# Two-layer hybrid block: attention with SSD, then mLSTM, plus decode

A Trainium2 kernel in Tile, and a series of changes to it. Each change is traced through the code, then its result is given.

The kernel runs 1024 prompt tokens and 8 decode tokens through two layers, the first with attention and a chunked SSD scan, the second with an mLSTM over eight heads. Projections split each fp32 operand into a high and a low part, and `mm3` accumulates three matmuls per term in PSUM. `Weights` streams weight blocks through the three `raw` slots, prefetching one block ahead, while large activations rotate through 15 `S` slots, 16 `X` slots and smaller pools. Side work such as attention units, SSD steps and normalisation pieces sits in deques whose closures are called between matmul groups, so the order of those calls fixes the code order. Tile derives the semaphores from that order and releases a slot once every access to its tile is done.

## The inputs

The reference program's inputs, by name, type and shape:

~~~text
x_prompt: float32 [1, 1024, 1024]
x_sample: float32 [8, 1, 1024]
cache_attn_k: float32 [1, 8, 1024, 8, 64]
cache_attn_v: float32 [1, 8, 1024, 8, 64]
state_ssd_conv: float32 [1, 8, 3, 1536]
state_ssd: float32 [1, 8, 16, 64, 128]
state_mlstm_conv: float32 [1, 8, 3, 4096]
state_mlstm_c: float32 [1, 8, 8, 256, 256]
state_mlstm_n: float32 [1, 8, 8, 256]
state_mlstm_m: float32 [1, 8, 8]
norm_w: float32 [2, 1024]
final_norm_w: float32 [1024]
w_in_even: float32 [1, 1024, 4624]
w_out_even: float32 [1, 1536, 1024]
ssd_conv_w: float32 [1, 4, 1536]
ssd_conv_b: float32 [1, 1536]
ssd_dt_bias: float32 [1, 16]
ssd_a_log: float32 [1, 16]
ssd_d: float32 [1, 16]
ssd_norm_w: float32 [1, 1024]
w_in_odd: float32 [1, 1024, 10256]
w_out_odd: float32 [1, 2048, 1024]
mlstm_conv_w: float32 [1, 4, 4096]
mlstm_conv_b: float32 [1, 4096]
mlstm_igate_b: float32 [1, 8]
mlstm_fgate_b: float32 [1, 8]
mlstm_norm_w: float32 [1, 2048]
~~~

## The kernel

This version passes the check below. Parts that the changes do not touch are left out, as marked.

~~~python
from collections import deque
from contextlib import ExitStack
import concourse.bass as bass
from concourse import mybir
F32 = mybir.dt.float32
F32R = mybir.dt.float32r
AF = mybir.ActivationFunctionType
ALU = mybir.AluOpType
AX = mybir.AxisListType
PSUM = bass.MemoryType.PSUM
DRAM = bass.MemoryType.DRAM
T = 1032
NP = 1024
NS = 8
CH = 344
W1 = 388
VC = 258
KB = 3
SLABS0 = 15
SLABS1 = 15
PS_MM = 3
EPS = 1e-6
PIECES = ((0, 256), (256, 256), (512, 520))
LOG1P = [1.0, 1.0 / 3, 1.0 / 5, 1.0 / 7, 1.0 / 9, 1.0 / 11, 1.0 / 13, 1.0 / 15]
def body(ctx, tc, I, O):
    nc = tc.nc
    V, A, G, PE = nc.vector, nc.scalar, nc.gpsimd, nc.tensor
# ... lines 28 to 30 left out
    def pool(name, bufs=1, stack=ctx, **kw):
        return stack.enter_context(tc.tile_pool(name=name, bufs=bufs, **kw))
    gcst = pool("gcst")
    smg = pool("smg", 2)
    xpool = pool("xpool", 16)
    rawp = pool("rawp", 3)
    tmpp = pool("tmpp", 4)
    ps = pool("ps", 4, space=PSUM)
    dr = pool("dr", 1, space=DRAM)
    cur = {}
    def scope(tag, slabs):
        st = ctx.enter_context(ExitStack())
        cur["stack"] = st
        cur["cst"] = pool("cst" + tag, 1, st)
        cur["sm"] = pool("sm" + tag, 2, st)
        cur["slab"] = pool("slab" + tag, slabs, st)
        return st
    def S(name, dt=F32):
        return cur["slab"].tile([128, 1040], dt, tag="S", name=name)
    def XS(name, dt=F32R):
        return xpool.tile([128, 1040], dt, tag="X", name=name)
    def EP(name, dt=F32):
        return cur["ep"].tile([128, 1040], dt, tag="E", name=name)
    def SM(name, shape, bufs=2, dt=F32):
        return cur["sm"].tile(shape, dt, tag=name, name=name, bufs=bufs)
    def R(name, shape, bufs=2):
        return SM(name, shape, bufs, F32R)
    def MM(name="mm"):
        return ps.tile([128, 512], F32, tag="mm", name=name, bufs=PS_MM)
    def X(name="ax"):
        return ps.tile([128, 512], F32, tag="ax", name=name, bufs=8 - PS_MM)
    def TMP(name="tmp"):
        return tmpp.tile([128, 520], F32, tag="tmp", name=name)
    def D(name, shape):
        return dr.tile(shape, F32, name=name)
    def C(name, shape, src=None, p=None):
        t = (p or cur["cst"]).tile(shape, F32, name=name)
        if src is not None:
            load(t, src)
        return t
    def split(hi, lo, src, eng=V):
        A.copy(hi, src)
        eng.tensor_tensor(lo, src, hi.bitcast(F32), sub)
    def raw_load(src, n):
        raw = rawp.tile([128, 1040], F32, tag="raw", name="raw")
        load(raw[:, :n], src)
        return raw
    def wsplit(src, n, th, tl, eng=V, raw=None):
        raw = raw_load(src, n) if raw is None else raw
        split(th[:, :n], tl[:, :n], raw[:, :n], eng)
        return th, tl
    def mm3(out, terms, side=()):
        n = 3 * len(terms)
        i = 0
        side = deque(side)
        every = len(terms) // (len(side) + 1)
        for j, (ah, al, bh, bl) in enumerate(terms):
            if side and j and j % every == 0:
                side.popleft()()
            for l, r in ((ah, bh), (ah, bl), (al, bh)):
                PE.matmul(out, l, r, start=i == 0, stop=i == n - 1)
                i += 1
    class Weights:
        def __init__(self, srcs, engs=(V,), first=()):
            self.engs = deque(engs)
            self.first = deque(first)
            self.srcs = deque(srcs)
            self.raws = deque()
            self.ready = deque()
        def load(self, ahead=1):
            while len(self.raws) < min(ahead, len(self.srcs)):
                self.raws.append(raw_load(*self.srcs[len(self.raws)]))
        def fetch(self):
            if self.srcs:
                self.load()
                src, n = self.srcs.popleft()
                p = cur["w"]
                th = p.tile([128, 1024], F32R, tag="wh", name="wh")
                tl = p.tile([128, 1024], F32R, tag="wl", name="wl")
                eng = self.first.popleft() if self.first else self.engs[0]
                self.ready.append(wsplit(src, n, th, tl, eng, self.raws.popleft()))
                self.engs.rotate(-1)
                self.load()
        def next(self, ahead=1):
            while len(self.ready) <= ahead and self.srcs:
                self.fetch()
            return self.ready.popleft()
    def proj_c(w, xh, xl, c, side=()):
        p = MM("pf")
        cs = slice(c * CH, (c + 1) * CH)
        terms = []
        for k in range(8):
            ws = slice(k * 128, (k + 1) * 128)
            terms.append((w[0][:, ws], w[1][:, ws], xh[k][:, cs], xl[k][:, cs]))
        mm3(p[:, :CH], terms, side)
        return p
    layer0 = scope("0", SLABS0)
    xs0 = []
    def x_load(c0, n):
        kk = 1024 // min(n, 512)
        tiles = [S(f"x{c0}").rearrange("p (j t) -> p j t", j=kk)[:, :, :n] if n == 520 else S(f"x{c0}")[:, : kk * n].rearrange("p (j t) -> p j t", j=kk) for _ in range(8 // kk)]
        for j, t in enumerate(tiles):
            load(t, I["xT"][:, j * kk : j * kk + kk, c0 : c0 + n])
        xs0.append(lambda k: tiles[k // kk][:, k % kk])
    x_load(*PIECES[0])
    ident = C("ident", [128, 128], I["ident"], gcst)
    normw = C("normw", [128, 2, 8], I["normw"], gcst)
    ones = C("ones", [128, 128], None, gcst)
# ... lines 139 to 141 left out
    def blocks(n):
        w = 65 if n == 260 else 128
        return w, [(o, min(w, n - o)) for o in range(0, n, w)]
    def stat_r(accs, n, scale, post):
        p = X("pst")
        r = smg.tile([128, 8], F32, tag="str", name="str")
        w, bl = blocks(n)
        for j, (o, m) in enumerate(bl):
            for i, acc in enumerate(accs):
                PE.matmul(p[:m, j : j + 1], acc[:, o : o + m], ones[:, 0:1], start=i == 0, stop=i == len(accs) - 1)
# ... lines 152 to 160 left out
    def r_bcast(r, n):
        out = []
        for j, (o, m) in enumerate(blocks(n)[1]):
# ... lines 164 to 166 left out
            dg = smg.tile([128, 128], F32, tag="dg", name="dg")
            V.tensor_scalar(dg[:m, :m], ident[:m, :m], r[:m, j : j + 1], None, mult)
            PE.matmul(p[:, o % 512 : o % 512 + m], ones[:m, :], dg[:m, :m], start=True, stop=True)
        return out
    def hsum(acc, src, first, dve=False):
        q = acc if first else TMP("sq")[:, : src.shape[-1]]
        if dve:
            V.tensor_tensor(q, src, src, mult)
        else:
            A.activation(q, src, AF.Square)
        if not first:
            V.tensor_tensor(acc, acc, q, add)
    def scaled(t, src, wcol, pbs):
        for o, w, p in pbs:
            V.scalar_tensor_tensor(t[:, o : o + w], src[:, o : o + w], wcol, p[:, :w], mult, mult)
    def sink(src, wcol, pbs, hi, lo, eng=V, xs=None):
        scaled(src, src, wcol, pbs)
        split(hi, lo, src, eng)
        if xs is not None:
            split(xs[:, 0:8], xs[:, 8:16], src[:, 512:520])
    def pairs(tiles):
        return lambda k, c0, w: tiles[k // 2][:, (k % 2) * 520 + c0 : (k % 2) * 520 + c0 + w]
    def gate_c(w, xh, xl, c, dst, side=()):
        p = proj_c(w, xh, xl, c, side)
        th = TMP("gth")
        A.copy(dst, p[:, :CH])
        A.activation(th[:, :CH], p[:, :CH], AF.Tanh, scale=0.5)
        V.scalar_tensor_tensor(dst, th[:, :CH], 1.0, dst, add, mult)
    def conv_c(w, xh, xl, c, raw, samp, side=()):
        p = proj_c(w, xh, xl, c, side)
        if c < 2:
            A.copy(raw[:, 3 + c * CH : 3 + (c + 1) * CH], p[:, :CH])
        else:
            A.copy(raw[:, 3 + 2 * CH : 3 + NP], p[:, : CH - 8])
            A.copy(samp, p[:, CH - 8 : CH])
    def conv_taps(raw, o, w4, b1, tail):
        A.activation(o[:, :NP], raw[:, 0:NP], AF.Identity, bias=b1, scale=w4[:, 0:1])
        for j in range(1, 4):
            V.scalar_tensor_tensor(o[:, :NP], raw[:, j : j + NP], w4[:, j : j + 1], o[:, :NP], mult, add)
        G.tensor_scalar(tail, raw[:, NP : NP + 3], 1.0, None, mult)
    def conv_act(raw, o):
        A.activation(raw[:, :NP], o[:, :NP], AF.Tanh)
        V.scalar_tensor_tensor(o[:, :NP], raw[:, :NP], 1.0, o[:, :NP], add, mult)
    def conv_raw(raw=None):
        raw = S("craw") if raw is None else raw
        G.memset(raw[:, 0:3], 0.0)
        return raw
# ... lines 214 to 216 left out
        def wb(j):
            return w[:, :, j : j + 1].broadcast_to([128, n, 8])
# ... lines 219 to 227 left out
    def conv_sample_act(t, y):
        A.activation(t, y, AF.Tanh)
        V.scalar_tensor_tensor(t, t, 1.0, y, add, mult)
        return t
# ... lines 232 to 254 left out
    def w1_fetch(g, j):
        th = w1p.tile([128, 2 * W1], F32R, tag="w1h", name="w1h")
        tl = w1p.tile([128, 2 * W1], F32R, tag="w1l", name="w1l")
        return wsplit(I["w1"][g, j], 2 * W1, th, tl, (V, G)[j % 2])
# ... lines 259 to 261 left out
    def bpump(n):
        for _ in range(n):
            if bg:
                bg.popleft()()
# ... lines 266 to 279 left out
        def stat():
            box["r"] = stat_r(box["acc"], n, 1.0 / 1024, 1.0)
        def bcast():
            box["p"] = r_bcast(box["r"], n)
        def out(k):
            sink(xs0[i](k), normw[:, 0, k : k + 1], box["p"], xh[k][:, cs], xl[k][:, cs], (V, G)[k % 2])
# ... lines 286 to 322 left out
    def pump(n=1):
        for _ in range(n):
            if side:
                side.popleft()()
# ... lines 327 to 329 left out
    def att_load(g):
        vv = vt[g][:, :1024].rearrange("p (b f) -> p b f", b=8)
        store(vcd[g].rearrange("(b p) f -> p b f", p=128), vv)
        store(O["av"].rearrange("(b p) f -> p b f", p=128)[:, :, g * 128 : g * 128 + 128], vv)
        vc[g] = S("vc")
        load(vc[g][:, :1024].rearrange("p (b q) -> p b q", b=2), vcd[g].rearrange("(b p r) f -> p b (r f)", b=2, r=4))
# ... lines 336 to 343 left out
    def att_a(u, g, b, j):
# ... lines 345 to 357 left out
        for h in range(2):
            P = u["P"][kind][h][:, x * 256 : x * 256 + n]
# ... lines 360 to 383 left out
    def att_b(u, g, b, j):
# ... lines 385 to 390 left out
        for h in range(2):
            P = u["P"][kind][h][:, x * 256 : x * 256 + n]
# ... lines 393 to 395 left out
        PT = TMP("PT")
# ... lines 397 to 432 left out
    attq.extend((3, f) for f in units[-1][1])
    def att_pump(n, limit):
        for _ in range(n):
            if attq and attq[0][0] < limit:
                attq.popleft()[1]()
# ... lines 438 to 469 left out
    def qk_T(g, b, qk):
        c0 = b * 128
        pt = X("pqk")
        for j in range(2):
            PE.transpose(pt[:, j * 128 : j * 128 + 128], qk[:, 2 * j : 2 * j + 2, :].rearrange("p a b -> p (a b)"), ident)
        A.activation(qT[g][:, c0 : c0 + 128], pt[:, 0:128], AF.Copy, scale=-0.125)
        V.tensor_copy(kT[g][:, c0 : c0 + 128], pt[:, 128:256])
    for g in range(4):
        while len(w1r) < 4:
            w1r.append(w1_fetch(*w1q.popleft()))
        wp = [w1r.popleft() for _ in range(4)]
        qT[g], kT[g], vt[g] = S("qT"), S("kT"), S("vt")
        prev = None
        for b in range(9):
            qk = qkv_block(g, b, wp, [lambda: att_pump(2, g)] * 1)
            if prev is not None:
                qk_T(g, b - 1, prev)
            prev = qk
            if b == 7 and w1q:
                w1r.append(w1_fetch(*w1q.popleft()))
            att_pump(2, g)
            if g == 0 and b < 4:
                bpump((10, 16, 10, 0)[b])
        att_load(g)
    w1stack.close()
    wstack0 = ctx.enter_context(ExitStack())
    cur["w"] = pool("wp0", 2, wstack0)
    cur["ep"] = pool("ep0", 3, wstack0)
    eap = pool("eap", 2, wstack0)
    wq0 = Weights([(I["wf"][f], 1024) for f in range(24)])
    dtb = C("dtb", [128, 16], I["dtb"].partition_broadcast(128))
    alog = C("alog", [128, 16], I["alog"].partition_broadcast(128))
    dtf = dtr.rearrange("p a b -> p (a b)")
    dta = C("dta", [128, 9, 16])
    dtaf = dta.rearrange("p a b -> p (a b)")
    acum = C("acum", [128, 128])
    nacum = C("nacum", [128, 128])
    wl = C("wl", [128, 128])
    dec = C("dec", [128, 128])
    acd = D("acd", [128, 128])
    def dt_prep():
        V.tensor_tensor(dtr, dtr, dtb.unsqueeze(1).broadcast_to([128, 9, 16]), add)
        softplus_neg(dtf, 144, False)
        A.activation(alog, alog, AF.Exp)
        V.tensor_scalar(alog, alog, -1.0, None, mult)
        V.tensor_tensor(dta, dtr, alog.unsqueeze(1).broadcast_to([128, 9, 16]), mult)
        pac = X("pac")
        PE.matmul(pac[:, 0:128], tri, dtaf[:, 0:128], start=True, stop=True)
        PE.matmul(pac[:, 128:256], ones, dtaf[:, 0:128], start=True, stop=True)
        PE.matmul(pac[:, 256:384], dtaf[:, 0:128], tri, start=True, stop=True)
        V.tensor_copy(acum, pac[:, 0:128])
        V.tensor_scalar(nacum, acum, -1.0, None, mult)
        V.tensor_tensor(wl, pac[:, 128:256], acum, sub)
        A.activation(wl, wl, AF.Exp)
        V.tensor_tensor(wl, wl, dtf[:, 0:128], mult)
        A.activation(dec, pac[:, 128:256], AF.Exp)
        act_sb = smg.tile([128, 128], F32, tag="dg", name="act_sb")
        V.tensor_copy(act_sb, pac[:, 256:384])
        store(acd, act_sb)
    decm = C("decm", [128, 129], I["decm"])
    q_b = C("q_b", [128, 64])
    k_b = C("k_b", [128, 64])
    v_b = C("v_b", [128, 64])
    dsc = C("dsc", [128, 129])
    dao = C("dao", [128, 66])
    attd = D("attd", [8, 512])
    asamp = C("asamp", [128, 4, 8])
    def dec_prep():
        for t, src in ((q_b, qd), (k_b, kd), (v_b, vd)):
            for hf in range(2):
                load(t[hf * 64 : hf * 64 + 64], src.rearrange("b (h d) -> (b h) d", d=64))
    def dec_k(j):
        t = EP("dk")
        load(t[:, :1024], I["ck"][:, j * 1024 : j * 1024 + 1024])
        tv = t[:, :1024].rearrange("p (a b) -> p a b", b=64)
        G.tensor_tensor(tv, tv, q_b.unsqueeze(1).broadcast_to([128, 16, 64]), mult)
        V.reduce_sum(dsc[:, j * 16 : j * 16 + 16], tv, AX.X)
    def dec_soft():
        t = SM("dnk", [128, 64], 1)
        V.tensor_tensor(t, q_b, k_b, mult)
        V.reduce_sum(dsc[:, 128:129], t, AX.X)
        V.scalar_tensor_tensor(dsc, dsc, 0.125, decm, mult, add)
        V.reduce_max(dao[:, 65:66], dsc, AX.X)
        nm_ = SM("dnm", [128, 1], 1)
        V.tensor_scalar(nm_, dao[:, 65:66], -1.0, None, mult)
        A.activation(dsc, dsc, AF.Exp, bias=nm_, accum_out=dao[:, 64:65])
    def dec_v(j):
        t = EP("dv")
        load(t[:, :1024], I["cv"][:, j * 1024 : j * 1024 + 1024])
        tv = t[:, :1024].rearrange("p (a b) -> p a b", b=128)
        G.tensor_tensor(tv, tv, dsc[:, 0:128].unsqueeze(1).broadcast_to([128, 8, 128]), mult)
        V.reduce_sum(dao[:, j * 8 : j * 8 + 8], tv, AX.X)
    def dec_fin():
        V.scalar_tensor_tensor(dao[:, 0:64], v_b, dsc[:, 128:129], dao[:, 0:64], mult, add)
        o2 = SM("do2", [64, 66], 1)
        load(o2, dao[64:128])
        e = SM("de", [64, 4], 1)
        V.tensor_tensor(e[:, 0:1], dao[0:64, 65:66], o2[:, 65:66], mx)
        V.tensor_tensor(e[:, 1:2], dao[0:64, 65:66], e[:, 0:1], sub)
        V.tensor_tensor(e[:, 2:3], o2[:, 65:66], e[:, 0:1], sub)
        A.activation(e[:, 1:3], e[:, 1:3], AF.Exp)
        V.tensor_scalar(o2[:, 0:65], o2[:, 0:65], e[:, 2:3], None, mult)
        V.scalar_tensor_tensor(o2[:, 0:65], dao[0:64, 0:65], e[:, 1:2], o2[:, 0:65], mult, add)
        V.reciprocal(e[:, 3:4], o2[:, 64:65])
        V.tensor_scalar(o2[:, 0:64], o2[:, 0:64], e[:, 3:4], None, mult)
        store(attd.rearrange("b (h d) -> (b h) d", d=64), o2[:, 0:64])
        o3 = TMP("do3")[:8, :512]
        load(o3, attd)
        att_state["o3"] = o3
    def dec_fin2():
        o3 = att_state["o3"]
        p = X("pda")
        for g in range(4):
            PE.transpose(p[:, g * 8 : g * 8 + 8], o3[:, g * 128 : g * 128 + 128], ident[:8, :8])
        V.tensor_copy(asamp.rearrange("p a b -> p (a b)"), p[:, 0:32])
    dq = deque([dec_prep])
    dq.extend(lambda j=j: dec_k(j) for j in range(8))
    dq.append(dec_soft)
    dq.extend(lambda j=j: dec_v(j) for j in range(8))
    dq.append(dec_fin)
    def rest():
        pass
    def dpump(n):
        for _ in range(n):
            if dq:
                dq.popleft()()
    scs = C("scs", [128, 12, 3, 8], I["scs"])
    xbs = C("xbs", [128, 12, 8])
    cvo = C("cvo", [128, 12, 3])
    xbc = []
    later = deque()
    for f in range(12):
        w = wq0.next()
        raw = conv_raw()
        o = S("cout")
        for c in range(3):
            conv_c(w, xh, xl, c, raw, xbs[:, f])
            if c == 1 and later:
                later.popleft()()
            if f < 6:
                att_pump(3, 4)
            if f > 3:
                dpump(1)
        conv_taps(raw, o, scw[:, f], scb[:, f : f + 1], cvo[:, f])
        later.append(lambda raw=raw, o=o: conv_act(raw, o))
        xbc.append(o)
        if f == 5:
            att_pump(80, 4)
        if f == 7:
            dt_prep()
    later.popleft()()
    xy, bc = xbc[:8], xbc[8:]
    store(O["sconv"], cvo)
    st = C("ssdst", [128, 1040])
    ssd_state = {}
    def ssd_prep(c, g):
        tok = slice(c * 128, c * 128 + 128)
        g0 = c * 16 + g * 8
        E = EP("sE")[:, :1024]
        load(E, acd[g0 : g0 + 8, :].rearrange("h i -> (h i)").partition_broadcast(128))
        Ev = E.rearrange("p (h i) -> p h i", h=8)
        Bt, Ct = bc[g], bc[2 + g]
        ea = None
        if c > 0:
            ea = eap.tile([128, 520], F32, tag="ea", name="ea")[:, :512]
            for u in range(2):
                src = acd[g0 : g0 + 8, :].rearrange("(j u) i -> u j i", u=2)[u]
                load(ea[u * 64 : u * 64 + 64].rearrange("p (j i) -> p j i", j=4), src.partition_broadcast(64))
        G.affine_select(Ev, Ev, [[0, 8], [1, 128]], ALU.is_ge, -1e30, base=0, channel_multiplier=-1)
        for h in range(8):
            A.activation(Ev[:, h], Ev[:, h], AF.Exp, bias=nacum[:, g0 + h : g0 + h + 1])
        if c > 0:
            A.activation(ea, ea, AF.Exp)
        pc = X("pcb")
        PE.matmul(pc[:, 0:128], Bt[:, tok], Ct[:, tok], start=True, stop=True)
        PE.transpose(pc[:, 128:256], Bt[:, tok], ident)
        V.tensor_tensor(Ev, Ev, pc[:, 0:128].unsqueeze(1).broadcast_to([128, 8, 128]), mult)
        bt = SM("sbt", [128, 128])
        A.copy(bt, pc[:, 128:256])
        px = X("pxt")
        for j in range(4):
            PE.transpose(px[:, j * 128 : j * 128 + 128], xy[4 * g + j][:, tok], ident)
        xx = S("sx")
        gi = slice(g0, g0 + 8)
        xd = xx[:, 0:512].rearrange("p (h d) -> p h d", h=8)
        xw = xx[:, 512:1024].rearrange("p (h d) -> p h d", h=8)
        pxv = px.rearrange("p (h d) -> p h d", h=8)
        V.tensor_tensor(xd, pxv, dtf[:, gi].unsqueeze(2).broadcast_to([128, 8, 64]), mult)
        V.tensor_tensor(xw, pxv, wl[:, gi].unsqueeze(2).broadcast_to([128, 8, 64]), mult)
        ssd_state[c, g] = (Ev, ea, bt, xx, xd)
    def ssd_main(c, g):
        tok = slice(c * 128, c * 128 + 128)
        gi = slice(c * 16 + g * 8, c * 16 + g * 8 + 8)
        Ev, ea, bt, xx, xd = ssd_state.pop((c, g))
        py = X("py")
        for j in range(4):
            for hh in range(2):
                h = 2 * j + hh
                o = py[hh * 64 : hh * 64 + 64, j * 128 : j * 128 + 128]
                PE.matmul(o, xd[:, h], Ev[:, h], start=True, stop=True)
        if c > 0:
            pi = X("pi")
            for j in range(4):
                PE.matmul(pi[:, j * 128 : j * 128 + 128], st[:, g * 512 + j * 128 : g * 512 + j * 128 + 128], bc[2 + g][:, tok], start=True, stop=True)
        pl = X("psl")
        PE.matmul(pl, bt, xx[:, 512:1024], start=True, stop=True)
        sg = st[:, g * 512 : g * 512 + 512]
        if c > 0:
            V.tensor_tensor(ea, pi, ea, mult)
        if c == 0:
            V.tensor_copy(sg, pl)
        else:
            sv = sg.rearrange("p (h d) -> p h d", h=8)
            V.tensor_tensor(sv, sv, dec[:, gi].unsqueeze(2).broadcast_to([128, 8, 64]), mult)
            V.tensor_tensor(sg, sg, pl, add)
        for j in range(4):
            f = 4 * g + j
            V.scalar_tensor_tensor(xy[f][:, tok], xy[f][:, tok], dsk[:, f : f + 1], py[:, j * 128 : j * 128 + 128], mult, add)
            if c > 0:
                G.tensor_tensor(xy[f][:, tok], xy[f][:, tok], ea[:, j * 128 : j * 128 + 128], add)
    x_b = C("x_b", [128, 64])
    y_b = C("y_b", [128, 64])
    BC_b = C("BC_b", [128, 256])
    B_b, C_b = BC_b[:, 0:128], BC_b[:, 128:256]
    dsc2 = C("dsc2", [128, 4])
    sxd = D("sxd", [64, 128])
    sdd = D("sdd", [8, 32])
    syd = D("syd", [8, 1024])
    def dss_prep():
        t = conv_sample_act(*conv_sample_taps(xbs, scs, scw, scb, 12, O["sconvs"]))
        p = X("pss")
        tb = SM("dst5", [128, 96], 1)
        for a0, a1 in ((0, 8), (8, 10), (10, 12)):
            V.tensor_copy(tb[:, a0 * 8 : a1 * 8].rearrange("p (b a) -> p b a", b=8), t[:, a0:a1, :].rearrange("p a b -> p b a"))
        PE.transpose(p[:64, 0:128], tb[:, 0:64], ident)
        for j in range(2):
            PE.transpose(p[:16, 128 + j * 128 : 256 + j * 128], tb[:, 64 + 16 * j : 80 + 16 * j], ident)
        t2 = smg.tile([128, 128], F32, tag="dg", name="dst2")[:64]
        V.tensor_copy(t2, p[:64, 0:128])
# ... lines 709 to 737 left out
    def dss_fin():
        V.scalar_tensor_tensor(y_b, x_b, dsc2[:, 2:3], y_b, mult, add)
        store(syd.rearrange("b (h d) -> (b h) d", d=64), y_b)
    def dss_load():
        o3 = rawp.tile([128, 1040], F32, tag="raw", name="so3")[:8, :1024]
        load(o3, syd)
        att_state["o3"] = o3
    def dss_fin2():
        o3 = att_state["o3"]
        p = X("psy")
        for f in range(8):
            PE.transpose(p[:, f * 8 : f * 8 + 8], o3[:, f * 128 : f * 128 + 128], ident[:8, :8])
        for f in range(8):
            V.tensor_copy(xy[f][:, NP:T], p[:, f * 8 : f * 8 + 8])
# ... lines 752 to 757 left out
    def mix_y(hv, alloc):
# ... lines 759 to 762 left out
        def zload(f):
            z = eap.tile([128, 520], F32, tag="ea", name="zl")
            load(z[:, :n], zd[f, :, c0 : c0 + n])
            zs.append(z)
# ... lines 767 to 776 left out
        def stat():
            box["r"] = stat_r([box["acc"]], n, 0.25 / 1024, 0.5)
        def bcast():
            box["p"] = r_bcast(box["r"], n)
        def out(k):
            if k % 2 == 0:
                for u in range(2):
                    yop[hv][u].append(alloc(k // 2, u))
            hi, lo = (pairs(yop[hv][u])(k, 0, n) for u in range(2))
            sink(xy[k][:, c0 : c0 + n], snw[:, k : k + 1], box["p"], hi, lo)
# ... lines 787 to 789 left out
    def mix_att(hv, src, ps_):
        n = 520 if hv else 512
        for p in ps_:
            for u in range(2):
                aop[hv][u].append(XS("ao"))
            r, hi, lo = (t.rearrange("p (j t) -> p j t", j=2)[:, :, :n] for t in (src(p), aop[hv][0][p], aop[hv][1][p]))
            split(hi, lo, r)
    def out_f(wq, nk, ops, hv, res, dst, done=None):
        n = 520 if hv else 512
        r = TMP("res")
        load(r[:, :n], res)
        if dst is None:
            dst = r
        pieces = ((0, 264, MM("po")), (264, 256, X("po"))) if hv else ((0, 512, MM("po")),)
        def mms(i, wt, piece):
            c0, m, p = piece
            w, o = wt
            ah, al = (ops[hv][u](i, c0, m) for u in range(2))
            ws = slice(o, o + 128)
            for q, (wt, at) in enumerate(((w[0], ah), (w[0], al), (w[1], ah))):
                PE.matmul(p[:, :m], wt[:, ws], at, start=i == 0 and q == 0, stop=i == nk - 1 and q == 2)
        def evac(piece):
            c0, m, p = piece
            V.tensor_tensor(dst[:, c0 : c0 + m], p[:, :m], r[:, c0 : c0 + m], add)
        if done is None:
            for i in range(nk):
                wt = wq(i)
                for piece in pieces:
                    mms(i, wt, piece)
            for piece in pieces:
                evac(piece)
        else:
            wts = [wq(i) for i in range(nk)]
            steps = deque()
            for piece in pieces:
                for i in range(nk):
                    mms(i, wts[i], piece)
                    if steps and i in ((7, 11) if nk == 16 else (4, 10)):
                        steps.popleft()()
                evac(piece)
                new = done(dst, piece[0], piece[1])
                steps.extendleft(new[1::-1])
                steps.extend(new[2:])
            while steps:
                steps.popleft()()
        return dst[:, :n]
    def wstream(wts):
        st_ = {"n": 0}
        def get(i):
            if st_["n"] % 8 == 0:
                st_["w"] = wts.next()
            o = (st_["n"] % 8) * 128
            st_["n"] += 1
            return st_["w"], o
        return get
    sq = deque((c, g) for c in range(8) for g in range(2))
    pend = deque()
    def ssd_a():
        if sq:
            k = sq.popleft()
            ssd_prep(*k)
            pend.append(k)
    def ssd_b():
        if len(pend) > 1 or (pend and not sq):
            ssd_main(*pend.popleft())
    def ssd_pump(n=1):
        for _ in range(n):
            ssd_a()
            ssd_b()
    wqo = Weights([(I["wo0"][j], 1024) for _ in range(2) for j in range(12)], (G,))
    gA = []
    ssd_pump(1)
    for f in range(12):
        w = wq0.next()
        if f == 1:
            dec_fin2()
        if f == 8:
            ssd_pump(20)
            while pend:
                ssd_main(*pend.popleft())
            store(O["ssd"], st[:, :1024])
            mix_y(0, lambda k, u: S("mh", F32R) if u == 0 or k == 0 else EP("ml", F32R))
        if f == 11:
            wqo.fetch()
        for c in range(3):
            t = TMP("gz")
            c0 = c * CH
            if f >= 8:
                a = TMP("al")
                n = min(CH, NP - c0)
                load(a[:, :n], ad[f - 8, :, c0 : c0 + n])
                if c == 2:
                    G.tensor_scalar(a[:, n:CH], asamp[:, f - 8], 1.0, None, mult)
            own = f < 8 and (c < 2 or f < 2)
            gate_c(w, xh, xl, c, t[:, :CH], [ssd_a] if own else ())
            if f < 8:
                store(zd[f][:, c0 : c0 + CH], t[:, :CH])
                if own:
                    ssd_b()
                if c == 2 and f < 7 or f == 0 and c == 1 or f == 7 and c != 1:
                    dpump(1)
                continue
            if c == 2:
                dpump(1)
            if f % 2 == 0 and c == 0:
                gA.append(S("gA"))
# ... lines 896 to 904 left out
    bpump(40)
    mix_att(0, lambda p: gA[p], (0, 1))
    def operand(hv, u):
        def f(i, c0, w):
            if i < 8:
                return pairs(yop[hv][u])(i, c0, w)
            return pairs(aop[hv][u])(i - 8, c0, w)
        return f
    xsm = gcst.tile([128, 8, 16], F32R, name="xsm")
    hacc = st
    xh1, xl1 = [], []
    def xn1_piece(c0, n, accs, src):
        box = {}
        def stat():
            box["r"] = stat_r(accs, n, 1.0 / 1024, 1.0)
        def bcast():
            box["p"] = r_bcast(box["r"], n)
        def out(k):
            if c0 == 0:
                xh1.append(XS(f"yh{k}"))
                xl1.append(XS(f"yl{k}"))
            hi, lo = (t[k][:, c0 : c0 + n] for t in (xh1, xl1))
            x = src(k)
            scaled(x, x, normw[:, 1, k : k + 1], box["p"])
            split(hi, lo, x, G if c0 and k % 2 else V)
            if c0 + n == T:
                split(xsm[:, k, 0:8], xsm[:, k, 8:16], x[:, n - 8 : n])
        return [stat, bcast] + [lambda k=k: out(k) for k in range(8)]
    def xn1_tail(dst, o, n):
        store(h1d[7][:, 512 + o : 512 + o + n], dst[:, o : o + n])
        sq = TMP("sq")[:, :n]
        A.activation(sq, dst[:, o : o + n], AF.Square)
        return xn1_piece(512 + o, n, [hacc[:, 520 + o : 520 + o + n], sq], lambda k: pairs(h1)(k, o, n))
    def h1_reload(k):
        t = eap.tile([128, 520], F32, tag="ea", name="h1r")[:, :512]
        load(t, h1d[k][:, 0:512])
        return t
    def attB(p):
        r = rawp.tile([128, 1040], F32, tag="raw", name="atB")
        load(r.rearrange("p (j t) -> p j t", j=2), zd[8 + 2 * p : 10 + 2 * p, :, 512:T].rearrange("j p t -> p j t"))
        return r
    h1 = None
    ops = [[operand(hv, u) for u in range(2)] for hv in range(2)]
    wst = wstream(wqo)
    for hv in range(2):
        n = 520 if hv else 512
        c0 = 512 * hv
        if hv:
            h1 = [S("h1") for _ in range(4)]
        for f in range(8):
            dst = pairs(h1)(f, 0, n) if hv else None
            if hv and f == 7:
                bpump(40)
            dst = out_f(wst, 12, ops, hv, I["xT"][:, f, c0 : c0 + n], dst, xn1_tail if hv and f == 7 else None)
            if hv and f == 7:
                continue
            store(h1d[f][:, c0 : c0 + n], dst)
            hsum(hacc[:, hv * 520 : hv * 520 + n], dst, f == 0)
            if hv == 0:
                if f == 0:
                    mix_y(1, lambda k, u: S("mh", F32R))
                if f < 7:
                    bpump(3)
                if f in (4, 6):
                    mix_att(1, attB, (f // 2 - 2,))
            elif f == 1:
                bg.extend(xn1_piece(0, 512, [hacc[:, 0:512]], lambda k: h1_reload(k)[:, :512]))
            if hv and f > 1:
                bpump(2)
    xh, xl = xh1, xl1
    wstack0.close()
    layer0.close()
    layer1 = scope("1", SLABS1)
    cur["w"] = pool("wp1", 2, layer1)
    wq1 = Weights([(I[n_][h, j], 1024) for h in range(8) for n_, cnt in (("wq", 4), ("wz", 2)) for j in range(cnt)], (G,), (V, V))
    gb = C("gb", [128, 16], I["gb"].partition_broadcast(128))
    wgr = TMP("wgr")[:, :128].rearrange("p (a b) -> p a b", b=16)
    load(wgr, I["wg"])
    wgs = S("wgs", F32R)[:, :256].rearrange("p (a b) -> p a b", b=32)
    split(wgs[:, :, 0:16], wgs[:, :, 16:32], wgr)
    mnw = C("mnw", [128, 16], I["mnw"])
# ... lines 986 to 1015 left out
    def gates_c(c):
        p = MM("pg")
        cs = slice(c * CH, (c + 1) * CH)
        for k in range(8):
            PE.matmul(p[:32, :CH], wgs[:, k], xh[k][:, cs], start=k == 0, stop=False)
            PE.matmul(p[:32, :CH], wgs[:, k], xl[k][:, cs], start=False, stop=k == 7)
        A.copy(g32[:32, cs], p[:32, :CH])
# ... lines 1023 to 1049 left out
    def gates_c2():
        pa = X("paT")
        PE.transpose(pa[:64, 0:128], av, ident)
        gp = gt["gp"] = [smg.tile([128, 128], F32, tag="dg", name="gp")[:64] for j in range(2)]
        V.tensor_copy(gp[0], pa[:64, 0:128])
        V.tensor_tensor_scan(gp[1], gp[0], gp[0], -1e30, mx, mx)
        V.tensor_scalar(gr2[:, 0:8], blk[:64, 0:8], gp[1][:, 127:128], None, mult)
# ... lines 1057 to 1086 left out
    def gates_f():
        pmu = X("pmu")
        PE.transpose(pmu[:, 0:64], gt["gp"][1], ident[:64, :64])
        V.tensor_tensor(nm2, bcm, pmu[:, 0:64], add)
        A.activation(nm2, nm2, AF.Exp, scale=-1.0)
        V.tensor_scalar(nm2, nm2, 2.0, None, mult)
# ... lines 1093 to 1120 left out
    def ml_prep(hd, c):
# ... lines 1122 to 1124 left out
        E = SM("mE", [128, 128], 3)
# ... lines 1126 to 1194 left out
    def dml_load(g, j):
        t = S("dC")
        load(t[:, :1024], I["mcs"][g][:, j * 1024 : j * 1024 + 1024])
        dcq.append(t)
    def dml_group(g):
# ... lines 1200 to 1261 left out
        def fin2():
            ph = X("pdh")
            for j in range(2):
                PE.transpose(ph[:, j * 16 : j * 16 + 16], o32[:, j * 128 : j * 128 + 128], ident[:16, :16])
            for h2 in range(2):
                for j in range(2):
# ... lines 1268 to 1270 left out
        dprep.extend([rest, rest, prep, rest, scalars])
        side.extend(lambda j=j: step(j) for j in range(8))
        side.extend([fin, fin2])
    wvp = deque((h, j) for h in range(8) for j in range(4))
    wvr = deque()
    wvraw = deque()
    def wv_load():
        if wvp and not wvraw:
            wvraw.append(raw_load(I["wvo"][wvp[0][0], wvp[0][1]], 1024))
    def wv_fetch(n):
        for _ in range(n):
            wv_load()
            wvp.popleft()
            wvr.append(wsplit(None, 1024, S("wvh", F32R), S("wvl", F32R), G, wvraw.popleft()))
    def vo_block(hd, c, wv):
        p = MM("pvo")
        g, h2 = divmod(hd["h"], 2)
        if c < 8:
            terms = []
            for k in range(8):
                o = (k % 2) * 512
                terms.append((xh[k][:, c * 128 : c * 128 + 128], xl[k][:, c * 128 : c * 128 + 128], wv[k // 2][0][:, o : o + 512], wv[k // 2][1][:, o : o + 512]))
            mm3(p, terms)
            vv = (R("mvh", [128, VC]), R("mvl", [128, VC]))
            for u in range(2):
                G.tensor_scalar(vv[u][:, 256:VC], two[:, u], 1.0, None, mult)
            split(vv[0][:, 0:256], vv[1][:, 0:256], p[:, 0:256])
            tho = SM("mtho", [128, 256])
            A.activation(tho, p[:, 256:512], AF.Tanh, scale=0.5)
            hd["v", c] = (vv, tho)
        else:
            for k in range(8):
                o = (k % 2) * 512
                for u in range(2):
                    PE.matmul(p[:16], xsm[:, k], wv[k // 2][u][:, o : o + 512], start=k == 0 and u == 0, stop=k == 7 and u == 1)
            vo8 = TMP("vo8")[:, :512]
            A.copy(vo8[:16], p[:16])
            for u in range(2):
                for j in range(2):
                    store(svo[u, j, g, :, h2], vo8[u * 8 : u * 8 + 8, j * 256 : j * 256 + 256])
# ... lines 1311 to 1317 left out
    def head_end(hd):
        h = hd["h"]
        for j in range(2):
            store(O["mc"][h, j * 128 : j * 128 + 128], hd["C"][:, j, 0:256])
        V.tensor_scalar(nout[:, 2 * h : 2 * h + 2], hd["C"][:, :, 256], 0.5, None, mult)
    tail = deque()
    later = deque()
    def slot(c):
        if c == 1 and later:
            later.popleft()()
        for q in (gsteps, tail, dprep):
            if q:
                q.popleft()()
    for h in range(8):
        g, h2 = divmod(h, 2)
        hd = {"h": h}
        qk = []
        for j in range(4):
            t_ = 4 * h + j
            if h == 0 and j < 2:
                if j == 0:
                    wts = [wq1.next(1), wq1.next(0)]
                    raws = [conv_raw(rawp.tile([128, 1040], F32, tag="raw", name="craw")) for _ in range(2)]
                    for cs in ((0, 1), (2,)):
                        for c in cs:
                            for u in range(2):
                                conv_c(wts[u], xh, xl, c, raws[u], mxs[:, u])
                        for c in cs:
                            gates_c(c)
                raw = raws[j]
            else:
                w = wq1.next()
                raw = conv_raw()
                for c in range(3):
                    conv_c(w, xh, xl, c, raw, mxs[:, j])
                    slot(c)
                    if c == 2 and (h2 or j > 1):
# ... lines 1355 to 1367 left out
        for j in range(2):
# ... lines 1369 to 1378 left out
            if h2 or j == 0:
                pump(1)
        while later or gsteps:
            slot(1)
        wv = [wvr.popleft() for _ in range(4)]
        hd["C"] = SM("Cst", [128, 2, VC], 1)
        for c in range(9):
            vo_block(hd, c, wv)
            if c == 1:
                p = X("pms")
                PE.transpose(p[:32, 0:128], t.rearrange("p a b -> p (a b)"), ident)
                t2 = TMP("mst2")[:32, :128]
                V.tensor_copy(t2, p[:32, 0:128])
# ... lines 1392 to 1396 left out
            if c == 7 and h:
                dml_load(*((g, 0) if h2 else (g - 1, 3)))
        tail.append(lambda hd=hd: mstage(hd, 9))
        tail.append(lambda hd=hd: head_end(hd))
        if h2 == 1:
            tail.append(lambda g=g: dml_group(g))
    wqf = Weights([(I["wo1"][f][:, o * 1024 : o * 1024 + 1024], 1024) for _ in range(2) for f in range(8) for o in range(2)], (V, G))
    hld = deque()
    def hT_load(hv, ks):
        for k in ks:
            r = S("hld") if hv else rawp.tile([128, 1040], F32, tag="raw", name="hld")
            rv = r.rearrange("p (j t) -> p j t", j=2)
            load(rv[:, :, :512], hTd[2 * k : 2 * k + 2, :, 512 * hv : 512 * hv + 512].rearrange("j p t -> p j t"))
            hld.append(rv)
    def hT_half(hv, mh, ml, ks):
        n = 520 if hv else 512
        for k in ks:
            al = S if hv and k < KB else XS
            mh.append(al("oh", F32R))
            ml.append(al("ol", F32R))
            if not hld:
                hT_load(hv, (k,))
            rv = hld.popleft()
# ... lines 1420 to 1423 left out
    mixA, mixB = ([], []), ([], [])
    wqf.fetch()
    hT_half(0, *mixA, range(1))
    wqf.fetch()
# ... lines 1428 to 1430 left out
    box = {}
    def fin_norm(hv, o, n, sq=[]):
        c0 = 512 * hv + o
        y2 = box[hv]
        bx = {}
        def stat():
            bx["r"] = stat_r([yacc[:, hv * 520 + o : hv * 520 + o + n]] + sq, n, 1.0 / 1024, 1.0)
        def bcast():
            bx["p"] = r_bcast(bx["r"], n)
# ... lines 1440 to 1446 left out
        return [stat, rest, bcast] + [lambda k=k: one(k) for k in range(8)]
    def last(dst, o, n):
        sq = TMP("sq")[:, :n]
        A.activation(sq, dst[:, o : o + n], AF.Square)
        return [f for f in fin_norm(1, o, n, [sq]) if f is not rest]
# ... lines 1452 to 1493 left out
def host_inputs(inp):
# ... lines 1495 to 1499 left out
    def cols(v, n):
        return c(v.reshape(n, 128).T)
# ... lines 1502 to 1512 left out
    def ftiles(w):
        k, n = w.shape
        return w.reshape(k // 128, 128, n // 128, 128).transpose(2, 1, 0, 3).reshape(n // 128, 128, k)
# ... lines 1516 to 1525 left out
    d["ddp"] = c(np.tile(dd, 8).reshape(128, 1))
# ... lines 1527 to 1536 left out
    def count(dist):
        return ((dist >= 0) & (dist <= 128)).astype(int) + ((dist >= 0) & (dist <= 512) & (dist % 4 == 0)) + ((dist >= 0) & (dist <= 2048) & (dist % 16 == 0))
    def lnc(dist):
        n = count(dist)
        return np.where(n > 0, np.log(np.maximum(n, 1)), -1e30).astype(f32)
# ... lines 1542 to 1584 left out
OUTS = {
# ... lines 1586 to 1632 left out
def kernel(**inputs):
# ... lines 1634 to 1640 left out
    for n, a in arrays.items():
        feed["in_" + n] = a
        I[n] = nc.dram_tensor("in_" + n, a.shape, F32, kind="ExternalInput").ap()
    for n, shape in OUTS.items():
        O[n] = nc.dram_tensor("out_" + n, shape, F32, kind="ExternalOutput").ap()
# ... lines 1646 to 1650 left out
~~~

## The check

Each version is built for the chip and then run in the instruction-level simulator with its race detector on. The run must end, and the outputs must be finite and agree with the reference within bounds. A version can fail by a data race (a PSUM bank conflict among them), a semaphore race, a deadlock, NaN or inf, wrong values, a read of memory that it has not written, or a refusal by the build. The simulator fills memory that was never written with NaN and refuses most reads of bytes that still belong to an earlier tile. Tile gives a tile its slot at its first write; tiles of one tag take their slots in the order in which the code first writes them, while other ready work may be reordered; a deadlock over slots is found when the kernel is built.

## Change 1, to the kernel above

~~~diff
--- before.py
+++ after.py
@@ -16,8 +16,7 @@
 W1 = 388
 VC = 258
 KB = 3
-SLABS0 = 15
-SLABS1 = 15
+SLABS = 15
 PS_MM = 3
 EPS = 1e-6
 PIECES = ((0, 256), (256, 256), (512, 520))
@@ -37,16 +36,16 @@
     tmpp = pool("tmpp", 4)
     ps = pool("ps", 4, space=PSUM)
     dr = pool("dr", 1, space=DRAM)
+    slab = pool("slab", SLABS)
     cur = {}
-    def scope(tag, slabs):
+    def scope(tag):
         st = ctx.enter_context(ExitStack())
         cur["stack"] = st
         cur["cst"] = pool("cst" + tag, 1, st)
         cur["sm"] = pool("sm" + tag, 2, st)
-        cur["slab"] = pool("slab" + tag, slabs, st)
         return st
     def S(name, dt=F32):
-        return cur["slab"].tile([128, 1040], dt, tag="S", name=name)
+        return slab.tile([128, 1040], dt, tag="S", name=name)
     def XS(name, dt=F32R):
         return xpool.tile([128, 1040], dt, tag="X", name=name)
     def EP(name, dt=F32):
@@ -91,7 +90,8 @@
                 PE.matmul(out, l, r, start=i == 0, stop=i == n - 1)
                 i += 1
     class Weights:
-        def __init__(self, srcs, engs=(V,), first=()):
+        def __init__(self, srcs, engs=(V,), first=(), slabs=0):
+            self.slabs = slabs
             self.engs = deque(engs)
             self.first = deque(first)
             self.srcs = deque(srcs)
@@ -105,8 +105,12 @@
                 self.load()
                 src, n = self.srcs.popleft()
                 p = cur["w"]
-                th = p.tile([128, 1024], F32R, tag="wh", name="wh")
-                tl = p.tile([128, 1024], F32R, tag="wl", name="wl")
+                if self.slabs:
+                    self.slabs -= 1
+                    th, tl = (S(x, F32R)[:, :1024] for x in ("wh", "wl"))
+                else:
+                    th = p.tile([128, 1024], F32R, tag="wh", name="wh")
+                    tl = p.tile([128, 1024], F32R, tag="wl", name="wl")
                 eng = self.first.popleft() if self.first else self.engs[0]
                 self.ready.append(wsplit(src, n, th, tl, eng, self.raws.popleft()))
                 self.engs.rotate(-1)
@@ -124,7 +128,7 @@
             terms.append((w[0][:, ws], w[1][:, ws], xh[k][:, cs], xl[k][:, cs]))
         mm3(p[:, :CH], terms, side)
         return p
-    layer0 = scope("0", SLABS0)
+    layer0 = scope("0")
     xs0 = []
     def x_load(c0, n):
         kk = 1024 // min(n, 512)
@@ -856,7 +860,7 @@
         for _ in range(n):
             ssd_a()
             ssd_b()
-    wqo = Weights([(I["wo0"][j], 1024) for _ in range(2) for j in range(12)], (G,))
+    wqo = Weights([(I["wo0"][j], 1024) for _ in range(2) for j in range(12)])
     gA = []
     ssd_pump(1)
     for f in range(12):
@@ -927,6 +931,8 @@
             x = src(k)
             scaled(x, x, normw[:, 1, k : k + 1], box["p"])
             split(hi, lo, x, G if c0 and k % 2 else V)
+            if c0 == 512 and k == 7:
+                wq1.fetch()
             if c0 + n == T:
                 split(xsm[:, k, 0:8], xsm[:, k, 8:16], x[:, n - 8 : n])
         return [stat, bcast] + [lambda k=k: out(k) for k in range(8)]
@@ -943,6 +949,7 @@
         r = rawp.tile([128, 1040], F32, tag="raw", name="atB")
         load(r.rearrange("p (j t) -> p j t", j=2), zd[8 + 2 * p : 10 + 2 * p, :, 512:T].rearrange("j p t -> p j t"))
         return r
+    wq1 = Weights([(I[n_][h, j], 1024) for h in range(8) for n_, cnt in (("wq", 4), ("wz", 2)) for j in range(cnt)], (V,), slabs=2)
     h1 = None
     ops = [[operand(hv, u) for u in range(2)] for hv in range(2)]
     wst = wstream(wqo)
@@ -955,6 +962,7 @@
             dst = pairs(h1)(f, 0, n) if hv else None
             if hv and f == 7:
                 bpump(40)
+                wq1.fetch()
             dst = out_f(wst, 12, ops, hv, I["xT"][:, f, c0 : c0 + n], dst, xn1_tail if hv and f == 7 else None)
             if hv and f == 7:
                 continue
@@ -974,9 +982,8 @@
     xh, xl = xh1, xl1
     wstack0.close()
     layer0.close()
-    layer1 = scope("1", SLABS1)
+    layer1 = scope("1")
     cur["w"] = pool("wp1", 2, layer1)
-    wq1 = Weights([(I[n_][h, j], 1024) for h in range(8) for n_, cnt in (("wq", 4), ("wz", 2)) for j in range(cnt)], (G,), (V, V))
     gb = C("gb", [128, 16], I["gb"].partition_broadcast(128))
     wgr = TMP("wgr")[:, :128].rearrange("p (a b) -> p a b", b=16)
     load(wgr, I["wg"])
@@ -1281,7 +1288,7 @@
         for _ in range(n):
             wv_load()
             wvp.popleft()
-            wvr.append(wsplit(None, 1024, S("wvh", F32R), S("wvl", F32R), G, wvraw.popleft()))
+            wvr.append(wsplit(None, 1024, S("wvh", F32R), S("wvl", F32R), V, wvraw.popleft()))
     def vo_block(hd, c, wv):
         p = MM("pvo")
         g, h2 = divmod(hd["h"], 2)
@@ -1400,7 +1407,7 @@
         tail.append(lambda hd=hd: head_end(hd))
         if h2 == 1:
             tail.append(lambda g=g: dml_group(g))
-    wqf = Weights([(I["wo1"][f][:, o * 1024 : o * 1024 + 1024], 1024) for _ in range(2) for f in range(8) for o in range(2)], (V, G))
+    wqf = Weights([(I["wo1"][f][:, o * 1024 : o * 1024 + 1024], 1024) for _ in range(2) for f in range(8) for o in range(2)])
     hld = deque()
     def hT_load(hv, ks):
         for k in ks:
~~~

The change replaces the two per-layer slab pools with one `slab` pool, fetches the first two `wq1` weights into it just before and during the last `out_f` of layer 0, and moves several weight splits from `G` to `V`. Two things are to be checked: whether the 15 `S` slots cover the tiles live at both `wq1.fetch()` calls, and whether the `raw` slots are released in the order that layer 1 takes them.

`mix_y(1, lambda k, u: S("mh", F32R))` allocates for both `u` at each even `k`: 4 × 2 = 8 `S` tiles. `h1` adds 4. Before the last `out_f` these 12 are live, and the first `wq1.fetch()` makes 14 of 15. The second call follows `out(7)` of the piece at 512. Inside the second piece's loop `out_f` pops steps only at `i` 4 and 10, so that `out(7)` comes in `while steps`, after every matmul on the `mh` tiles. Those matmuls use no `wq1` weight, so slots come free for the second pair. `slab` is entered on `ctx`, so `layer0.close()` leaves all four weight tiles in place.

Each `fetch` ends with `self.load()`, so after two fetches the first two `raw` tiles have been split and a third is held. `wq1.next(1)` and `wq1.next(0)` find two ready pairs and fetch nothing. The two `craw` tiles take the two freed slots: 1 + 2 = 3. At `j` 2, `wq1.next()` splits the held tile before it loads another, so that load waits only on earlier code.

Verdict: it passes the check.

Result: the version passed the check.

## Change 2, to the kernel above

~~~diff
--- before.py
+++ after.py
@@ -931,7 +931,6 @@
                 split(xsm[:, k, 0:8], xsm[:, k, 8:16], x[:, n - 8 : n])
         return [stat, bcast] + [lambda k=k: out(k) for k in range(8)]
     def xn1_tail(dst, o, n):
-        store(h1d[7][:, 512 + o : 512 + o + n], dst[:, o : o + n])
         sq = TMP("sq")[:, :n]
         A.activation(sq, dst[:, o : o + n], AF.Square)
         return xn1_piece(512 + o, n, [hacc[:, 520 + o : 520 + o + n], sq], lambda k: pairs(h1)(k, o, n))
~~~

The change removes from `xn1_tail` the store of `dst` columns into `h1d[7]`. Two things are to be checked: whether every column of `h1d[7]` that a later load reads is written by a store that remains, and whether the loop's `store(h1d[f][:, c0 : c0 + n], dst)` is reached for each `hv` and `f` whose data no other store writes.

The loop's `store(h1d[f][:, c0 : c0 + n], dst)` covers columns 0:512 of all eight blocks at `hv` 0. At `hv` 1, with `c0` 512 and `n` 520, it covers 512:1032 for `f` 0 to 6. The removed line ran once for each piece of the last `out_f`, (0, 264) and (264, 256), and so wrote 512:776 and 776:1032 of `h1d[7]`. `h1_reload` reads only 0:512, but the upper half has a reader too. `scaled(x, x, ...)` normalises the `h1` tiles in place and `layer0.close()` ends their pool, so `h1d` is the only copy left of the residual that layer 1's `out_f` adds. It fetches that with `load(r[:, :n], res)`, where `n` is 520 at `hv` 1.

For `hv` 1 and `f` 7 the loop meets `if hv and f == 7:` and `continue` before its own store. No remaining store therefore writes any of the 128 × 520 elements of `h1d[7][:, 512:1032]`. The residual load for block 7 finds the simulator's NaN in all of them.

Verdict: it produces NaN or inf.

Result: the version produced NaN or inf.

~~~text
NonfiniteError: h1d_4708 has 66560 nan elements, 100%
~~~

## Change 3, on top of change 1

~~~diff
--- before.py
+++ after.py
@@ -500,7 +500,8 @@
     cur["w"] = pool("wp0", 2, wstack0)
     cur["ep"] = pool("ep0", 3, wstack0)
     eap = pool("eap", 2, wstack0)
-    wq0 = Weights([(I["wf"][f], 1024) for f in range(24)])
+    conv_order = [8, 10, 0, 1, 2, 3, 9, 11, 4, 5, 6, 7]
+    wq0 = Weights([(I["wf"][f], 1024) for f in conv_order + list(range(12, 24))])
     dtb = C("dtb", [128, 16], I["dtb"].partition_broadcast(128))
     alog = C("alog", [128, 16], I["alog"].partition_broadcast(128))
     dtf = dtr.rearrange("p a b -> p (a b)")
@@ -546,7 +547,7 @@
         t = EP("dk")
         load(t[:, :1024], I["ck"][:, j * 1024 : j * 1024 + 1024])
         tv = t[:, :1024].rearrange("p (a b) -> p a b", b=64)
-        G.tensor_tensor(tv, tv, q_b.unsqueeze(1).broadcast_to([128, 16, 64]), mult)
+        V.tensor_tensor(tv, tv, q_b.unsqueeze(1).broadcast_to([128, 16, 64]), mult)
         V.reduce_sum(dsc[:, j * 16 : j * 16 + 16], tv, AX.X)
     def dec_soft():
         t = SM("dnk", [128, 64], 1)
@@ -561,7 +562,7 @@
         t = EP("dv")
         load(t[:, :1024], I["cv"][:, j * 1024 : j * 1024 + 1024])
         tv = t[:, :1024].rearrange("p (a b) -> p a b", b=128)
-        G.tensor_tensor(tv, tv, dsc[:, 0:128].unsqueeze(1).broadcast_to([128, 8, 128]), mult)
+        V.tensor_tensor(tv, tv, dsc[:, 0:128].unsqueeze(1).broadcast_to([128, 8, 128]), mult)
         V.reduce_sum(dao[:, j * 8 : j * 8 + 8], tv, AX.X)
     def dec_fin():
         V.scalar_tensor_tensor(dao[:, 0:64], v_b, dsc[:, 128:129], dao[:, 0:64], mult, add)
@@ -600,30 +601,8 @@
     scs = C("scs", [128, 12, 3, 8], I["scs"])
     xbs = C("xbs", [128, 12, 8])
     cvo = C("cvo", [128, 12, 3])
-    xbc = []
+    xbc = {}
     later = deque()
-    for f in range(12):
-        w = wq0.next()
-        raw = conv_raw()
-        o = S("cout")
-        for c in range(3):
-            conv_c(w, xh, xl, c, raw, xbs[:, f])
-            if c == 1 and later:
-                later.popleft()()
-            if f < 6:
-                att_pump(3, 4)
-            if f > 3:
-                dpump(1)
-        conv_taps(raw, o, scw[:, f], scb[:, f : f + 1], cvo[:, f])
-        later.append(lambda raw=raw, o=o: conv_act(raw, o))
-        xbc.append(o)
-        if f == 5:
-            att_pump(80, 4)
-        if f == 7:
-            dt_prep()
-    later.popleft()()
-    xy, bc = xbc[:8], xbc[8:]
-    store(O["sconv"], cvo)
     st = C("ssdst", [128, 1040])
     ssd_state = {}
     def ssd_prep(c, g):
@@ -632,7 +611,7 @@
         E = EP("sE")[:, :1024]
         load(E, acd[g0 : g0 + 8, :].rearrange("h i -> (h i)").partition_broadcast(128))
         Ev = E.rearrange("p (h i) -> p h i", h=8)
-        Bt, Ct = bc[g], bc[2 + g]
+        Bt, Ct = xbc[8 + g], xbc[10 + g]
         ea = None
         if c > 0:
             ea = eap.tile([128, 520], F32, tag="ea", name="ea")[:, :512]
@@ -652,7 +631,7 @@
         A.copy(bt, pc[:, 128:256])
         px = X("pxt")
         for j in range(4):
-            PE.transpose(px[:, j * 128 : j * 128 + 128], xy[4 * g + j][:, tok], ident)
+            PE.transpose(px[:, j * 128 : j * 128 + 128], xbc[4 * g + j][:, tok], ident)
         xx = S("sx")
         gi = slice(g0, g0 + 8)
         xd = xx[:, 0:512].rearrange("p (h d) -> p h d", h=8)
@@ -674,7 +653,7 @@
         if c > 0:
             pi = X("pi")
             for j in range(4):
-                PE.matmul(pi[:, j * 128 : j * 128 + 128], st[:, g * 512 + j * 128 : g * 512 + j * 128 + 128], bc[2 + g][:, tok], start=True, stop=True)
+                PE.matmul(pi[:, j * 128 : j * 128 + 128], st[:, g * 512 + j * 128 : g * 512 + j * 128 + 128], xbc[10 + g][:, tok], start=True, stop=True)
         pl = X("psl")
         PE.matmul(pl, bt, xx[:, 512:1024], start=True, stop=True)
         sg = st[:, g * 512 : g * 512 + 512]
@@ -688,9 +667,43 @@
             V.tensor_tensor(sg, sg, pl, add)
         for j in range(4):
             f = 4 * g + j
-            V.scalar_tensor_tensor(xy[f][:, tok], xy[f][:, tok], dsk[:, f : f + 1], py[:, j * 128 : j * 128 + 128], mult, add)
+            V.scalar_tensor_tensor(xbc[f][:, tok], xbc[f][:, tok], dsk[:, f : f + 1], py[:, j * 128 : j * 128 + 128], mult, add)
             if c > 0:
-                G.tensor_tensor(xy[f][:, tok], xy[f][:, tok], ea[:, j * 128 : j * 128 + 128], add)
+                G.tensor_tensor(xbc[f][:, tok], xbc[f][:, tok], ea[:, j * 128 : j * 128 + 128], add)
+    sq = deque([(c, g) for g in range(2) for c in range(4)] + [(c, g) for c in range(4, 8) for g in range(2)])
+    pend = deque()
+    def ssd_a():
+        if sq:
+            k = sq.popleft()
+            ssd_prep(*k)
+            pend.append(k)
+    def ssd_b():
+        if len(pend) > 1 or (pend and not sq):
+            ssd_main(*pend.popleft())
+    for i, f in enumerate(conv_order):
+        w = wq0.next()
+        raw = conv_raw()
+        o = S("cout")
+        for c in range(3):
+            conv_c(w, xh, xl, c, raw, xbs[:, f])
+            if c == 1 and later:
+                later.popleft()()
+            if i < 6:
+                att_pump(3, 4)
+            if 4 < i < 11:
+                dpump(1)
+            if i > 7 and c > 0:
+                (ssd_a if c == 1 else ssd_b)()
+        conv_taps(raw, o, scw[:, f], scb[:, f : f + 1], cvo[:, f])
+        later.append(lambda raw=raw, o=o: conv_act(raw, o))
+        xbc[f] = o
+        if i == 5:
+            att_pump(80, 4)
+            dt_prep()
+    later.popleft()()
+    xy, bc = [xbc[f] for f in range(8)], [xbc[f] for f in range(8, 12)]
+    dpump(40)
+    store(O["sconv"], cvo)
     x_b = C("x_b", [128, 64])
     y_b = C("y_b", [128, 64])
     BC_b = C("BC_b", [128, 256])
@@ -846,16 +859,6 @@
             st_["n"] += 1
             return st_["w"], o
         return get
-    sq = deque((c, g) for c in range(8) for g in range(2))
-    pend = deque()
-    def ssd_a():
-        if sq:
-            k = sq.popleft()
-            ssd_prep(*k)
-            pend.append(k)
-    def ssd_b():
-        if len(pend) > 1 or (pend and not sq):
-            ssd_main(*pend.popleft())
     def ssd_pump(n=1):
         for _ in range(n):
             ssd_a()
@@ -884,11 +887,11 @@
                 load(a[:, :n], ad[f - 8, :, c0 : c0 + n])
                 if c == 2:
                     G.tensor_scalar(a[:, n:CH], asamp[:, f - 8], 1.0, None, mult)
-            own = f < 8 and (c < 2 or f < 2)
+            own = f < 8 and (c == 0 or c == 1 and f in (1, 3, 5))
             gate_c(w, xh, xl, c, t[:, :CH], [ssd_a] if own else ())
             if f < 8:
                 store(zd[f][:, c0 : c0 + CH], t[:, :CH])
-                if own:
+                if own or f == 7:
                     ssd_b()
                 if c == 2 and f < 7 or f == 0 and c == 1 or f == 7 and c != 1:
                     dpump(1)
~~~

The change reorders the convolution tiles by `conv_order`, starts the SSD steps inside that loop with a new `sq` order, moves `dt_prep` earlier, and puts the decode multiplies on `V`. Two things are to be checked: whether every `xbc` tile that `ssd_prep` and `ssd_main` use has already passed `conv_act`, and whether the `E` and `S` slots suffice while `dec_v`, the convolutions and pending SSD steps share them.

`conv_order` puts tiles 8, 10, 0, 1, 2, 3 at `i` 0 to 5. Each later iteration runs the previous tile's `conv_act` at `c == 1`, so these six are finished at `i` 6. The first `ssd_a` runs at `i` 8, after that iteration's pop. The four calls at `i` 8 to 11 take (0, 0) to (3, 0) from `sq`, which read only `xbc[8]`, `xbc[10]` and `xbc[0]` to `xbc[3]`. The first step with `g` 1 is in `ssd_pump(1)`, after the final `later.popleft()()`. `dt_prep` stores `acd` at `i` 5, and `c` ascends within each `g`, so `st` is carried correctly.

From `i` 9 every `ssd_a` is followed by an `ssd_main`, so at most two prepared steps wait. They hold two `E` slots; a `dv` tile, finished by its own `V.reduce_sum`, takes the third. Two `ea` and two `sbt` slots suffice likewise.

At `i` 11 the `S` tiles are 11 `cout`, two `craw` and one `sx`: 14. `conv_act` frees one before (3, 0) takes one, and `ssd_main` frees another before the twelfth `cout`. The peak at `i` 11 is 14 of 15.

Verdict: it passes the check.

Result: the version passed the check.

## Change 4, to the kernel above

~~~diff
--- before.py
+++ after.py
@@ -931,7 +931,6 @@
                 split(xsm[:, k, 0:8], xsm[:, k, 8:16], x[:, n - 8 : n])
         return [stat, bcast] + [lambda k=k: out(k) for k in range(8)]
     def xn1_tail(dst, o, n):
-        store(h1d[7][:, 512 + o : 512 + o + n], dst[:, o : o + n])
         sq = TMP("sq")[:, :n]
         A.activation(sq, dst[:, o : o + n], AF.Square)
         return xn1_piece(512 + o, n, [hacc[:, 520 + o : 520 + o + n], sq], lambda k: pairs(h1)(k, o, n))
@@ -956,9 +955,9 @@
             if hv and f == 7:
                 bpump(40)
             dst = out_f(wst, 12, ops, hv, I["xT"][:, f, c0 : c0 + n], dst, xn1_tail if hv and f == 7 else None)
+            store(h1d[f][:, c0 : c0 + n], dst)
             if hv and f == 7:
                 continue
-            store(h1d[f][:, c0 : c0 + n], dst)
             hsum(hacc[:, hv * 520 : hv * 520 + n], dst, f == 0)
             if hv == 0:
                 if f == 0:
~~~

The change removes the per-piece store to `h1d[7]` from `xn1_tail` and moves the loop's `store(h1d[f]...)` ahead of the `continue`, so that it also runs for the last `f`. Two things are to be checked: whether `dst` holds the unnormalised residual when that store reads it after `out_f` returns, and whether the `h1` tile behind it stays allocated until the store has read it.

For `f` 7 at `hv` 1, `dst` is `pairs(h1)(7, 0, 520)`, columns 520:1040 of `h1[3]`. After each `evac`, `out_f` calls `done`, which is `xn1_tail`, and queues the steps of `xn1_piece`. Their source is `pairs(h1)(k, o, n)`, so `out(7)` works on the bytes of `dst`, and `scaled(x, x, normw[:, 1, k : k + 1], box["p"])` overwrites them with the normalised value. `while steps:` empties the queue for both pieces, 264 and 256 columns, before `return dst[:, :n]`. The moved store comes after that return, so Tile orders it behind both writes and it reads normalised data in all 520 columns.

The `h1` tile does stay allocated: a tile's release depends on all its accessors, the store included, so the read itself is legal.

`xh1` and `xl1` are still correct, because `split` takes them from the intended normalised value. But `h1d[7][:, 512:1032]` is the only place that could still hold that part of the residual once `layer0.close()` has run. Layer 1's `out_f` adds what is there, so features 896 to 1023 of tokens 512 onward, decode tokens included, receive the wrong residual.

Verdict: it gives wrong values.

Result: the version gave wrong values.

~~~text
output 0 (1, 1024, 1024): relative error 4.986e-02 (under 2e-2 is asked for); farthest at (0, 667, 963): 1.6873828172683716 for 2.5272414684295654
output 1 (8, 1, 1024): relative error 7.180e-02 (under 2e-2 is asked for); farthest at (2, 0, 984): 1.5141395330429077 for 2.242110013961792
output 2 (1, 1, 1024, 8, 64): relative error 3.318e-07 (under 2e-2 is asked for); farthest at (0, 0, 58, 7, 57): 2.6667659282684326 for 2.6667685508728027
output 3 (1, 1, 1024, 8, 64): relative error 3.303e-07 (under 2e-2 is asked for); farthest at (0, 0, 113, 1, 46): 3.423398494720459 for 3.42340087890625
output 4 (1, 1, 3, 1536): relative error 3.242e-07 (under 2e-2 is asked for); farthest at (0, 0, 0, 137): 2.7131428718566895 for 2.713141441345215
[cut]
~~~
